# A change to a kernel

A Trainium2 kernel in Tile. Each change is traced through the code before it is run; then its result is given, and at the end why.

## The inputs

From the reference program:

~~~python
D_MODEL = 1024
BATCH = 1
SEQ = 256
DEPTH = 2
PLE_DIM = 256
NSA_HEADS = 8
NSA_HEAD_DIM = 64
NSA_GROUPS = 2
NSA_Q_PER_GROUP = NSA_HEADS // NSA_GROUPS
CMP_BLOCK = 32
CMP_STRIDE = 16
CMP_HIDDEN = 4 * NSA_HEAD_DIM
SLC_BLOCK = 64
N_SELECT = 16
WINDOW = 512
Q_BLOCK = 128
RET_HEADS = 4
RET_HEAD_DIM = 128
RET_CHUNK = 128
ROPE_BASE = 10000.0
D_FF = 4 * D_MODEL
EPS = 1e-6
MASK_VALUE = -1e30
FORCE_SCORE = 1e4
NSA_Q_W = NSA_HEADS * NSA_HEAD_DIM
NSA_KV_W = NSA_GROUPS * NSA_HEAD_DIM
NSA_GATE_W = 3 * NSA_HEADS
RET_W = RET_HEADS * RET_HEAD_DIM
IN_SPLITS = (NSA_Q_W, NSA_KV_W, NSA_KV_W, NSA_KV_W, NSA_KV_W, NSA_KV_W, NSA_KV_W, NSA_GATE_W,
             RET_W, RET_W, RET_W, RET_W, D_MODEL, D_MODEL)
D_IN = sum(IN_SPLITS)
N_META = 16
BLOCK = 128
PAD = BLOCK - N_META
ROPE_THETA = 10000.0
NORM_EPS = 1e-6
MASK_VALUE_2 = -1e30
MLA_HEADS = 8
MLA_Q_LORA = 256
MLA_KV_LORA = 128
MLA_NOPE = 64
MLA_ROPE = 32
MLA_V = 64
MLA_QK = MLA_NOPE + MLA_ROPE
SB_HEADS = 8
def setup_inputs(seed=0):
    out = dict(first_inputs(seed))
    for name, value in second_inputs(seed + 1).items():
        if name != "x":
            out[name + "_2"] = value
    return out
def setup_inputs(seed=0):
    import zlib
    import numpy as np
    out = dict(_drawn_inputs(seed))
    spreads = {}
    factors = {'nsa_q_norm': 4.635,
     'nsa_k_norm': 4.069,
     'cmp_pos_k': 8.0,
     'cmp_pos_v': 3.13,
     'norm_ple': 3.335,
     'ln1_g_2': 6.541,
     'mla_cq_norm_g_2': 8.0,
     'mla_ckv_norm_g_2': 8.0,
     'mla_q_norm_g_2': 8.0,
     'mla_k_norm_g_2': 8.0,
     'diff_q_norm_g_2': 8.0,
     'diff_k_norm_g_2': 8.0,
     'diff_lambda_2': 8.0,
     'diff_out_norm_g_2': 8.0,
     'gate_b_2': 8.0,
     'ln2_g_2': 3.762}
    for name, (base, spread) in spreads.items():
        noise = np.random.default_rng([zlib.crc32(name.encode()), seed]).standard_normal(out[name].shape)
        drawn = base * np.exp(spread * noise) if base else spread * noise
        out[name] = __import__('jax').numpy.asarray(drawn.astype(out[name].dtype))
    for name, factor in factors.items():
        out[name] = (out[name] * factor).astype(out[name].dtype)
    return out
~~~

## The kernel

This version passes the check below. Parts that the changes do not touch are left out, as marked.

~~~python
import math
from contextlib import ExitStack, nullcontext
import numpy as np
import concourse.bass as bass
import concourse.tile as tile
from concourse import mybir
F32 = mybir.dt.float32
F32R = mybir.dt.float32r
AF = mybir.ActivationFunctionType
ALU = mybir.AluOpType
AX = mybir.AxisListType
PSUM = bass.MemoryType.PSUM
P = 128
D = 1024
S = 256
T2 = 272
NM = 16
EPS = 1e-6
NEG = -1e30
def constants():
# ... lines 21 to 49 left out
    sc = 128.0 ** -0.5
# ... lines 51 to 61 left out
    for nm, half, d in (("d", 32, 64), ("m", 16, 32)):
# ... lines 63 to 86 left out
class Null:
    def __getattr__(self, n):
        return self
    def __call__(self, *a, **k):
        return self
    def __getitem__(self, i):
        return self
    def __enter__(self):
        return self
    def __exit__(self, *a):
        return False
# ... lines 98 to 125 left out
RAW, HILO = 3, 4
LN_EXP = 6
MIX = ("rh", "ev", "ev64", "vp")
class Kernel:
    def __init__(self, tc, A, C, out, ctx, plan=None, dbg=None):
        self.dry = plan is None
# ... lines 132 to 136 left out
        self.pend = []
# ... lines 138 to 142 left out
        self.hp = pool("hp", 1)
        self.ps = pool("ps", 2, space=PSUM)
# ... lines 145 to 147 left out
        self.half = self.cp.tile([P, 16], F32, name="mhalf")
        nc.vector.memset(self.half, -0.5)
    def c(self, name, rows=P):
        o, n = CAT[name]
        return self.cons1[:rows, o:o + n] if o < N1 else self.cons[:rows, o - N1:o - N1 + n]
    def acc(self, name="acc"):
        return self.ps.tile([P, 512], F32, name=name, tag="acc", bufs=4)
    def pt(self, name="pt"):
        return self.ps.tile([P, 512], F32, name=name, tag="t", bufs=2)
    def sx(self, name="sx"):
        return self.ps.tile([P, 512], F32, name=name, tag="s", bufs=2)
    def tt(self, out, a, b, op):
        self.nc.vector.tensor_tensor(out, a, b, op)
# ... lines 161 to 168 left out
    def small(self, n, name="sm"):
        return self.hp.tile([P, 16], F32, name=name, tag="sm", bufs=24)[:, :n]
    def rsqrt(self, ss, p, n, mul, add, out=None):
        nc = self.nc
        v = self.small(n)[:p]
        r = self.small(n)[:p] if out is None else out
        nc.vector.tensor_scalar(v, ss, mul, add, ALU.mult, ALU.add)
        nc.gpsimd.tensor_tensor(r, v, self.half[:p, :n], ALU.pow)
        return r
# ... lines 178 to 182 left out
    def mm3(self, out, l, r, start, stop):
        mm = self.nc.tensor.matmul
        mm(out, l[0], r[0], start=start, stop=False)
        mm(out, l[0], r[1], start=False, stop=False)
        mm(out, l[1], r[0], start=False, stop=stop)
    def wdma(self):
        j = self.ndma
        src, a, n = self.plan[j]
        raw = self.wp.tile([P, 1024], F32, name="raw", tag="raw", bufs=RAW)
# ... lines 192 to 194 left out
    def wsplit(self):
        j = self.nsplit
        _, a, n = self.plan[j]
        raw = self.raws.pop(j)
# ... lines 199 to 229 left out
        self.pend = [(n - 1, f) for n, f in self.pend]
# ... lines 231 to 235 left out
        ps = [bank(), bank()]
# ... lines 237 to 268 left out
        ps = {}
# ... lines 270 to 313 left out
    def hT(self):
        return [self.hp.tile([P, 8, T2], F32R, name=f"h{x}", tag=f"h{x}", bufs=1) for x in "hl"]
# ... lines 316 to 326 left out
    def gains(self, names):
        nc = self.nc
        n = sum(2 * (w // P) for _, w in names)
        rows = self.cp.tile([P, P], F32, name="grow", tag="grow")
        at = 0
        for nm, w in names:
            k = 2 * (w // P)
            nc.sync.dma_start(rows[at:at + k], self.A[nm].rearrange("l (a p) -> (l a) p", p=P))
            at += k
        g = self.cp.tile([P, n], F32, name="gcol", tag=names[0][0])
        pt = self.pt()
        nc.tensor.transpose(pt[:, :n], rows[:n], self.ident[:n, :n])
        nc.vector.tensor_copy(g, pt[:, :n])
        at = 0
        for nm, w in names:
            k = w // P
            self.gcol[nm] = [g[:, at + l * k:at + (l + 1) * k] for l in range(2)]
            at += 2 * k
    def put_T(self, src, t, c, dst, scale=None, raw=None):
        pt = self.pt()
# ... lines 347 to 357 left out
    def gained(self, x, t, c, g, dst, raw=None):
        cs = slice(c * 512, (c + 1) * 512)
        self.pend.append((0, lambda: self.put_T(x[t][:, cs], t, c, dst, g, raw)))
    def rowstat(self, x, t, want=("r", "rh")):
        nc = self.nc
        sq = self.sp.tile([P, D], F32, name="sq", tag="tmp4k", bufs=2)
        ss = self.small(1)
        nc.scalar.activation(sq, x[t], AF.Square, accum_out=ss)
        o = self.hp.tile([P, 8], F32, name="rst", tag="rst", bufs=6)
# ... lines 367 to 417 left out
    def heads_rstd(self, src, n, d, mul, add, out=None):
# ... lines 419 to 421 left out
        ss = self.small(n)
        nc.vector.tensor_reduce(ss, s, axis=AX.X, op=ALU.add)
        return self.rsqrt(ss, P, n, mul, add, out)
    def block1(self, i, x, h, st, consts, before_gate, finish):
        nc, A, ap, sp = self.nc, self.A, self.ap, self.sp
        T = range(2)
# ... lines 428 to 449 left out
        V = [ap.tile([P, 2, P], F32, name=f"vnsa{t}", tag=f"vnsa{t}") for t in T]
# ... lines 451 to 478 left out
        def rope_ev(nm):
            def ev(t, ps):
                v = ps.rearrange("p (h a d) -> p h a d", h=4, a=2)
                bc = lambda a: crt[t][:, a].unsqueeze(1).unsqueeze(1).to_broadcast([P, 4, 2, 64])
# ... lines 483 to 511 left out
        fill2 = chain(cg(1304, 512, rope_ev("q")), cg(1816, 512, rope_ev("k")), cg(2328, 512,
                      lambda t, ps: nc.scalar.mul(rv[t], ps, st[t]["r"])), cg(2840, 512, ev_rg))
        fill3 = chain(*[cg(3352 + D + c * 512, 512, ev_m(1, c)) for c in T])
# ... lines 515 to 519 left out
        def kv_prep():
            yield 2.0
            for t in T:
# ... lines 523 to 525 left out
                nc.scalar.copy(kvT[:, :, t * P:(t + 1) * P], pt.rearrange("p (a n) -> p a n", a=4))
            zz = []
            for o in range(2):
# ... lines 529 to 532 left out
                for hf in range(2):
                    pr = slice(hf * 64, hf * 64 + 64)
                    kv5 = kvT[pr, 2 * o:2 * o + 2].rearrange("p g (n j two) -> p g n j two", n=16, two=2)
                    for jh in range(2):
                        for gg in range(2):
                            nc.vector.tensor_tensor(
                                zb[pr, jh * 8:jh * 8 + 8, gg, 0:15].rearrange("p j n -> p n j"),
                                kv5[:, gg, jh:jh + 15, :, hf],
                                posT[pr, o, jh * 8:jh * 8 + 8].unsqueeze(1).to_broadcast([64, 15, 8]), ALU.add)
                self.split(zh, zl, zb.rearrange("p j g n -> p j (g n)"))
                zz.append((zh, zl))
                yield 2.6
            cm["zz"] = zz
        def qk_prep():
            yield 3.0
            for t in T:
# ... lines 549 to 551 left out
                nc.scalar.mul(kT[:, :, t * P:(t + 1) * P], pt[:, :256].rearrange("p (a n) -> p a n", a=2), gk)
# ... lines 553 to 555 left out
                nc.scalar.mul(qT[:, :, t * P:(t + 1) * P], pt.rearrange("p (a n) -> p a n", a=4), gq)
                yield 2.6
        def compress():
            ys = []
            for o, nm in ((0, "k"), (1, "v")):
                zh, zl = cm["zz"][o] if not self.dry else (Null(), Null())
                ps = self.acc()[:32, :256]
                for u in range(4):
                    w = self.wload(lambda A: A["cmp_w1_" + nm][i][u * 512:(u + 1) * 512].rearrange("(a p) n -> p a n", p=P), 4, 256)
                    for a in range(4):
# ... lines 566 to 572 stand in the diff
                nc.vector.tensor_scalar(u, u, 0.044715, 1.0, ALU.mult, ALU.add)
                self.tt(u, u, ps, ALU.mult)
                nc.scalar.activation(u, u, AF.Tanh, scale=math.sqrt(2.0 / math.pi))
                nc.vector.scalar_tensor_tensor(y, u, 1.0, ps, ALU.add, ALU.mult)
                ys.append(y)
# ... lines 578 to 583 left out
            nc.scalar.mul(yT.rearrange("p a b -> p (a b)"), pt[:, :P], 0.5)
# ... lines 585 to 590 left out
            nc.scalar.copy(vc, pc[:32, 64:128])
            s = sp.tile([32, 64], F32, name="sqc", tag="sqc", bufs=1)
            ss = self.small(1)[:32]
            nc.scalar.activation(s, pc[:32, :64], AF.Square, accum_out=ss)
            r = self.rsqrt(ss, 32, 1, 1.0 / 64, EPS)
            kd = sp.tile([32, 2, 64], F32, name="kcd", tag="kcd", bufs=1)
            nc.vector.tensor_scalar(kd, pc[:32, :64].unsqueeze(1).to_broadcast([32, 2, 64]), r, None, ALU.mult)
# ... lines 598 to 602 left out
            nc.scalar.mul(kcT, pt[:, :32], gk)
            vb = sp.tile([P, 8, 64], F32, name="vb", tag="vb", bufs=1)
            self.tt(vb, pt[:, 64:128].unsqueeze(1).to_broadcast([P, 8, 64]),
                    self.c("blk").unsqueeze(2).to_broadcast([P, 8, 64]), ALU.mult)
            cm["kcT"], cm["vb"] = kcT, vb
# ... lines 608 to 610 left out
            for t in T:
                sx = [self.sx() for _ in range(2)]
                for hd in range(8):
                    gr, hp = hd // 4, hd % 4
                    pr = slice(gr * 64, gr * 64 + 64)
                    nc.tensor.matmul(sx[gr][:, hp * 16:(hp + 1) * 16], qT[pr, hp, t * P:(t + 1) * P],
# ... lines 617 to 619 left out
                bc = lambda a: a.unsqueeze(2).to_broadcast([P, 8, 16])
                bh = lambda nm, n: self.c(nm)[:, t * 16:(t + 1) * 16].unsqueeze(1).to_broadcast([P, n, 16])
                for gr in range(2):
                    self.tt(e[:, gr * 4:gr * 4 + 4], sx[gr][:, :64].rearrange("p (h n) -> p h n", h=4), bh("cadd", 4), ALU.add)
                self.tt(e, e, bc(rq[t]), ALU.mult)
                nc.vector.tensor_reduce(m, e, axis=AX.X, op=ALU.max)
                self.tt(e, e, bc(m), ALU.subtract)
# ... lines 627 to 697 left out
        def nsa(ya):
            Ps, PTs, po = {}, {}, {}
            stt = {}
            def s_stage(hd):
                gr, hp = hd // 4, hd % 4
                pr = slice(gr * 64, gr * 64 + 64)
                Ps[hd], stt[hd] = [], []
                for t in T:
                    K = P * (t + 1)
# ... lines 707 to 711 left out
                    mx, nm, sm = (s_[:, 2 * a:2 * a + 2] for a in range(3)) if not self.dry else (Null(), Null(), Null())
# ... lines 713 to 720 left out
                    Ps[hd].append(pe)
                    stt[hd].append(s_)
            def n_stage(hd):
                for t in T:
# ... lines 725 to 728 left out
                    for br in range(2):
                        pe = Ps[hd][t][:, br]
                        if t:
                            nc.scalar.mul(pe, pe, rc[:, br:br + 1])
                        else:
                            nc.vector.tensor_scalar(pe, pe, rc[:, br:br + 1], None, ALU.mult)
            def t_stage(hd):
# ... lines 736 to 743 left out
                nc.scalar.copy(e0, p0.rearrange("p (b n) -> p b n", b=2))
                nc.vector.tensor_copy(e1, p1[:, :256].rearrange("p (b n) -> p b n", b=2))
                PTs[hd] = (e0, e1)
            def v_stage(hd):
# ... lines 748 to 754 left out
                for br in range(2):
                    nc.tensor.matmul(po[c][orow, :S], V[0][:, br, gs], e0[:, br], start=br == 0, stop=False, skip_group_check=True)
                    nc.tensor.matmul(po[c][orow, P:S], V[1][:, br, gs], e1[:, br], start=False, stop=False, skip_group_check=True)
                if hh:
                    nc.tensor.matmul(po[c][:, :S], cm["vb"][:, 2 * c:2 * c + 2].rearrange("p a d -> p (a d)") if not self.dry else Null(),
                                     cm["PcT"] if not self.dry else Null(), start=False, stop=True, skip_group_check=True)
                    self.split(ya[0][:, c], ya[1][:, c], po[c][:, :S])
            for s in range(10):
                if 1 <= s < 9:
                    n_stage(s - 1)
                if s < 8:
                    s_stage(s)
# ... lines 767 to 775 stand in the diff
            def ev(t, ps):
                d = mgb[t][:, c * 512:(c + 1) * 512]
                nc.vector.scalar_tensor_tensor(d, d, 1.0, ps, ALU.add, ALU.mult)
            return ev
        def up_a(t, c, ps):
            cs = slice(c * 512, (c + 1) * 512)
            d = mga[t][:, cs] if not self.dry else Null()
            nc.vector.scalar_tensor_tensor(d, d, 1.0, ps, ALU.add, ALU.mult)
            self.tt(d, d, mgb[t][:, cs], ALU.add)
            self.pend.append((0, lambda: self.put_T(d, t, c, self.dst_q(mT), 0.5)))
# ... lines 786 to 803 left out
        pp = [ap.tile([P, D], F32, name=f"pp{t}", tag=f"mg1{t}") for t in T]
        def ple(c):
            cs = slice(c * 512, (c + 1) * 512)
            return self.cols("w_ple", i, c * 512, 512, act(pT), lambda t, ps: nc.scalar.mul(pp[t][:, cs], ps, 0.5), False, 2, self.sx)
# ... lines 808 to 810 left out
        def res(t, c, ps):
            cs = slice(c * 512, (c + 1) * 512)
            self.tt(x[t][:, cs], ps, x[t][:, cs], ALU.add)
            self.gained(x, t, c, self.gcol["norm_mlp"][i], self.dst_h(h2))
# ... lines 815 to 821 left out
        def ev2(t, c, ps):
            cs = slice(c * 512, (c + 1) * 512)
            nc.vector.scalar_tensor_tensor(x[t][:, cs], ps, st2[t]["r2"], x[t][:, cs], ALU.mult, ALU.add)
            self.gained(x, t, c, self.gcol["norm_ple"][i], self.dst_q(h3))
# ... lines 826 to 837 left out
    def pairs(self, name, i, r0, c0, act, n, evict, nk, wd=(128, 128)):
        ps = [self.acc("pa")[:wd[m], :n] for m in range(2)]
# ... lines 840 to 863 left out
    def col_sums(self, acc, tiles, mul, add, out=None):
        nc = self.nc
        pt = self.pt()
        n = len(tiles)
        v = self.small(4) if out is None else out
        for j, (q0, nq) in enumerate(tiles):
            nc.tensor.matmul(pt[:nq, j:j + 1], acc[:, q0:q0 + nq], self.c("ones")[:, :1], start=True, stop=True)
        f = n - 2
        if f:
            nc.vector.memset(v[:, :1], 1.0)
            nc.vector.tensor_scalar(v[:NM, :1], pt[:NM, :1], mul, add, ALU.mult, ALU.add)
        nc.vector.tensor_scalar(v[:, f:n], pt[:, f:n], mul, add, ALU.mult, ALU.add)
        return v[:, :n]
    def power(self, v, n):
        r = self.small(n)
        self.nc.gpsimd.tensor_tensor(r, v, self.half[:, :n], ALU.pow)
        return r
    def bcast(self, cols, tiles, b):
        nc = self.nc
        pt = self.pt()
        n = tiles[-1][0] + tiles[-1][1]
        f = tiles[0][0]
        for j, (q0, nq) in enumerate(tiles):
            dg = self.bp.tile([P, P], F32, name="dg", tag="dg", bufs=2)
            nc.vector.tensor_scalar(dg[:nq, :nq], self.ident[:nq, :nq], cols[j][:nq], None, ALU.mult)
            nc.tensor.matmul(pt[:, q0:q0 + nq], self.c("ones")[:nq], dg[:nq, :nq], start=True, stop=True)
        nc.scalar.copy(b[:, f:n], pt[:, f:n])
    def rope_gained(self, dst, src, tab, n, half, p):
        nc = self.nc
        ab = self.s2.tile([P, 1024], F32, name="rab", tag="rab", bufs=1)
        a = ab[:p, :n * 2 * half].rearrange("p (n a d) -> p n a d", n=n, a=2)
        b = ab[:p, 512:512 + n * 2 * half].rearrange("p (n a d) -> p n a d", n=n, a=2)
        bc = lambda k: tab[:, k].unsqueeze(1).to_broadcast([p, n, 2, half])
        self.tt(a, src, bc(0), ALU.mult)
        self.tt(b, src, bc(1), ALU.mult)
        nc.gpsimd.tensor_tensor(dst[:, :, 0], a[:, :, 0], b[:, :, 1], ALU.subtract)
        nc.gpsimd.tensor_tensor(dst[:, :, 1], b[:, :, 0], a[:, :, 1], ALU.add)
    def rope_tables(self, pool, nm, cs, g, half):
        t = pool.tile([P, 3, 2, 2, half], F32, name=nm, tag=nm)
        for k, fn in enumerate(("cos", "sin")):
            self.nc.gpsimd.tensor_tensor(
                t[:, :, k], self.c(cs + fn).rearrange("p (j d) -> p j d", j=3).unsqueeze(2).to_broadcast([P, 3, 2, half]),
                g.rearrange("p (a d) -> p a d", a=2).unsqueeze(1).to_broadcast([P, 3, 2, half]), ALU.mult)
        return t
    def block2(self, i, xT, h, sqa, rows, last, h_next):
        nc, A, tc, hp, bp = self.nc, self.A, self.tc, self.hp, self.bp
        TL = [(0, 16), (16, 128), (144, 128)]
        QL = TL[1:] if last else TL
        f0 = QL[0][0]
        nq_ = T2 - f0
        QS = slice(f0, T2)
        OS = slice(0, nq_)
        x0 = 16 - f0
# ... lines 917 to 928 stand in the diff
        aT = lambda hh, ts: lambda k: (hh[0][:, k, ts], hh[1][:, k, ts])
        with ExitStack() as cx:
            ap = cx.enter_context(self.pool("a2", 1))
            sp = self.s2 = cx.enter_context(self.pool("s2", 2))
            gb = sp.tile([P, 4, 96], F32, name="gb", tag="sqm", bufs=1)
            for k, (nm, n) in enumerate((("mla_q_norm_g_2", 96), ("mla_k_norm_g_2", 96), ("diff_q_norm_g_2", 64), ("diff_k_norm_g_2", 64))):
# ... lines 935 to 939 left out
            for k, nm in enumerate(("mla_q_norm_g_2", "mla_k_norm_g_2")):
                nc.sync.dma_start(g96[:64, k:k + 1], A[nm][i][:64].unsqueeze(1))
            tabs = {("m", z): self.rope_tables(ap, "tm" + z, "m", gb[:, k, 64:96], 16) for k, z in enumerate("qk")}
            tabs.update({("d", z): self.rope_tables(ap, "td" + z, "d", gb[:, 2 + k, :64], 32) for k, z in enumerate("qk")})
# ... lines 944 to 950 left out
            nc.vector.tensor_scalar(ls[:, 3:4], ls[:, 2:3], -lam_init, None, ALU.add)
            nlam = ls[:, 3:4]
            gdo = ap.tile([P, 1], F32, name="gdo", tag="gdo")
# ... lines 954 to 962 stand in the diff
                return ev
            cq = ap.tile([P, 4, T2], F32, name="cq", tag="cq")
            cqh = [ap.tile([P, 4, T2], F32R, name=f"cq{e}", tag=f"cq{e}") for e in "hl"]
            kr = ap.tile([32, T2], F32, name="kr", tag="kr")
            sqq = bp.tile([P, T2], F32, name="sqq", tag="sqa", bufs=2)
            sqk = bp.tile([P, T2], F32, name="sqk", tag="sqk", bufs=1)
            def ev_cq(m, ps):
                self.tt(cq[:, m], ps, bc, ALU.mult)
                self.split(cqh[0][:, m], cqh[1][:, m], cq[:, m], gcq[:, m:m + 1])
                self.square_in(sqq, cq[:, m], m == 0)
            def ev_ckv(m, ps):
                if m == 0:
                    self.tt(cq[:, 2], ps, bc, ALU.mult)
                    self.split(cqh[0][:, 2], cqh[1][:, 2], cq[:, 2], gck[:, 0:1])
                    self.square_in(sqk, cq[:, 2], True)
                else:
                    self.tt(kr, ps, bc[:32], ALU.mult)
            late = []
            drain(win(0, lambda m, ps: late.append((m, ps))))
            g_ = win(256, ev_ckv, (128, 32))
# ... lines 983 to 990 left out
            def gate_evict(col0, dst):
                def ev(m, ps):
                    d = dst(m)
                    self.tt(d, ps, bc[:, QS], ALU.mult)
# ... lines 995 to 997 left out
            def gates(b, dst):
                return chain(*[win(3488 + b * D + p2 * 256, gate_evict(b * 8 + 2 * p2, lambda m, p2=p2: dst(2 * p2 + m)), ts=QS)
                               for p2 in range(4)])
            def gates_raw(b, dst):
                def ev(p2):
                    return lambda m, ps: self.tt(dst(2 * p2 + m), ps, bc[:, QS], ALU.mult)
                return chain(*[win(3488 + b * D + p2 * 256, ev(p2), ts=QS) for p2 in range(4)])
            mg = lambda k: th[:, k, OS]
            def branch(b, o, t, p2):
                def ev(m, ps):
# ... lines 1008 to 1012 left out
                    elif b == 2:
# ... lines 1014 to 1016 left out
            def natural_v(vT, name):
                V = [ap.tile([P, 512], F32, name=f"{name}{j}", tag=f"V{j}") for j in range(3)]
                for j, (q0, nq) in enumerate(TL):
# ... lines 1020 to 1033 stand in the diff
            def join(o, vb, aM, oX, c):
                pm = self.acc("pm")
                mm(pm[:, :nq_], vb[:, c * P:(c + 1) * P], aM, start=True, stop=True)
                if f0 == 0:
# ... lines 1038 to 1047 left out
            Vm = [ap.tile([P, 512], F32, name=f"Vm{j}", tag=f"V{j}") for j in range(3)]
            qsc = ap.tile([P, 2, 3, 8], F32, name="qsc", tag="qsc")
            vq_ = ap.tile([P, 4], F32, name="vq", tag="vq")
            def natural(fn, nkc, n, k0, evict, js):
                w = self.wload(fn, nkc, n)
                for j in js:
                    q0, nq = TL[j]
                    ps = self.acc("pn")[:nq, :n]
                    for a in range(nkc):
                        self.mm3(ps, tuple(c[:, k0 + a, q0:q0 + nq] for c in cqh), (w[0][:, a], w[1][:, a]), a == 0, a == nkc - 1)
                    evict(j, nq, ps)
                self.wdone()
            def mla_prep():
                J = [0, 1, 2]
                JQ = [j for j in J if isq(j)]
                vq = self.col_sums(sqq, TL, 96 * EPS / 256, 96 * EPS * EPS, vq_)
                rk = self.power(self.col_sums(sqk, TL, 1.0 / 128, EPS), 3)
# ... lines 1065 to 1067 left out
                for j, (q0, nq) in enumerate(TL):
                    nc.tensor.transpose(pt[:nq, j * 32:(j + 1) * 32], kr[:, q0:q0 + nq], self.ident[:32, :32])
                for j, (q0, nq) in enumerate(TL):
# ... lines 1071 to 1073 left out
                    self.rope_gained(krr[:nq, j:j + 1].rearrange("p n (a d) -> p n a d", a=2),
                                     src.unsqueeze(1).rearrange("p n (a d) -> p n a d", a=2), tabs["m", "k"][:nq, j], 1, 16, nq)
                    nc.vector.tensor_scalar(krs[:nq, j:j + 1], krs[:nq, j:j + 1], 1.0 / 96, EPS, ALU.mult, ALU.add)
                yield 2.8
                def ev_q(c0, n):
                    return lambda j, nq, ps: nc.scalar.copy(q96[j][:nq].rearrange("p h d -> p (h d)")[:, c0:c0 + n], ps)
                def ev_kv(hh):
                    def ev(j, nq, ps):
                        v = ps.rearrange("p (h a d) -> p h a d", h=4, a=2)
                        nc.scalar.mul(k96[j][:nq, hh * 4:hh * 4 + 4, :64], v[:, :, 0], rk[:nq, j:j + 1])
                        nc.scalar.mul(Vm[j][:nq, hh * 256:(hh + 1) * 256].rearrange("p (h d) -> p h d", h=4), v[:, :, 1], rk[:nq, j:j + 1])
                    return ev
                for hh in range(2):
                    natural(lambda A: A["mla_w_ukv_2"][i][:, hh * 512:(hh + 1) * 512].unsqueeze(1), 1, 512, 2, ev_kv(hh), J)
                uq = lambda c0, n: lambda A: A["mla_w_uq_2"][i][:, c0:c0 + n].rearrange("(a p) n -> p a n", p=P)
                work = [("k", j) for j in J] + [("q", j) for j in JQ]
                rs = {}
                def n1(w_):
# ... lines 1092 to 1096 left out
                    ss = self.small(8)[:nq]
# ... lines 1098 to 1113 left out
                def n3(w_):
                    z_, j = work[w_]
                    q0, nq = TL[j]
                    z, dst, g = (k96[j][:nq], mkT, g96[:96, 1:2]) if z_ == "k" else (q96[j][:nq], mqT, g96[:96, 0:1])
# ... lines 1118 to 1136 left out
            def sc_stage(q, k, z, m):
# ... lines 1138 to 1142 left out
                for j in js:
                    q0, nq = TL[j]
                    mm(ps[:nq, at[j]:at[j] + q0 + nq], q[:, q0:q0 + nq], k[:, :q0 + nq], start=True, stop=True)
                for j in js:
                    q0, nq = TL[j]
                    K = q0 + nq
# ... lines 1149 to 1151 left out
                sc = qsc[:, z, :, m]
# ... lines 1153 to 1155 left out
                for j in js:
                    q0, nq = TL[j]
# ... lines 1158 to 1175 left out
            def meta_T(PM, nh):
                pt = self.pt()
                aM = sp.tile([P, T2], F32, name="aM", tag="aM", bufs=1)[:nh * 16, :nq_]
                for j, (q0, nq) in enumerate(TL):
                    if isq(j):
                        nc.tensor.transpose(pt[:nh * 16, q0 - f0:q0 - f0 + nq], PM[j][:nq, :nh].rearrange("p h k -> p (h k)"), self.ident[:nq, :nq])
                nc.scalar.copy(aM, pt[:nh * 16, :nq_])
# ... lines 1183 to 1185 left out
            def mla_attn():
                PM = new_PM()
                oX = ap.tile([P, 4, S], F32, name="oX", tag="oX")
                vb = meta_v(Vm, 8, 64)
                E, EA = {}, {}
                for s in range(10):
                    if 1 <= s < 9:
# ... lines 1193 to 1195 left out
                        for j, o_, n_ in PARTS:
                            nq = TL[j][1]
# ... lines 1198 to 1204 left out
                    if 2 <= s:
# ... lines 1206 to 1212 left out
                        mm(po[pr, :S], Vm[1][:, vs], ea[:, :256], start=True, stop=False, skip_group_check=True)
                        mm(po[pr, P:S], Vm[2][:, vs], ea[:, 256:], start=False, stop=True, skip_group_check=True)
                        if hh:
                            nc.scalar.copy(oX[:, c], po[:, :S])
# ... lines 1217 to 1222 left out
                for c in range(4):
                    join(oA, vb, aM, oX, c)
            sq_ = ap.tile([P, 4, T2], F32, name="sbq", tag="cqh")
            sk_ = ap.tile([P, 4, T2], F32, name="sbk", tag="cql")
# ... lines 1227 to 1233 stand in the diff
                oX = ap.tile([P, 4, S], F32, name="oX", tag="oX")
                kbs = ap.tile([P, 784], F32, name="KB", tag="KB")
                KB = kbs[:, :512].rearrange("p (c n) -> p c n", c=4)
                nc.gpsimd.memset(KB, 0.0)
                for c in range(4):
                    for hh in range(2):
                        pr = slice(hh * 64, hh * 64 + 64)
                        nc.gpsimd.tensor_copy(KB[pr, c, (2 * c + hh) * 16:(2 * c + hh + 1) * 16], sk_[pr, c, :NM])
# ... lines 1242 to 1251 left out
                def pv(hd):
# ... lines 1253 to 1259 left out
                    mm(po[pr, :S], V[1][:, vs], ex[:, :256], start=True, stop=False, skip_group_check=True)
                    mm(po[pr, P:S], V[2][:, vs], ex[:, 256:], start=False, stop=True, skip_group_check=True)
                    if hh:
                        nc.scalar.copy(oX[:, c], po[:, :S])
                yield 1.4
                for s in range(10):
                    if s < 8:
# ... lines 1267 to 1269 left out
                        mm(x_[:, :256], sk_[pr, c, 16:144], sq_[pr, c, 16:272], start=True, stop=False, skip_group_check=True)
                        mm(x_[:, 256:], sk_[pr, c, 144:272], sq_[pr, c, 144:272], start=False, stop=False, skip_group_check=True)
# ... lines 1272 to 1277 left out
                    if s == 0:
                        for c in range(4):
                            mm(Y, KB[:, c], sq_[:, c, QS], start=c == 0, stop=False, skip_group_check=True)
                        if f0 == 0:
# ... lines 1282 to 1288 stand in the diff
                        mm(x_, self.c("ntri"), a, start=False, stop=False, skip_group_check=True)
                        mm(x_[:, 128:256], self.c("nall"), a[:, 256:], start=False, stop=True, skip_group_check=True)
                        if hd == 0:
                            mm(Y, self.c("bdtri"), sy, start=False, stop=False, skip_group_check=True)
# ... lines 1293 to 1297 left out
                    if 2 <= s:
                        hd = s - 2
                        nh = self.c("nallh")[:, 112 - 16 * hd:240 - 16 * hd]
                        mm(Y[:, x0:], nh, SS.pop(hd)[:, :256], start=False, stop=hd == 7, skip_group_check=True)
# ... lines 1302 to 1307 left out
                for c in range(4):
                    join(oB, vb, aM, oX, c)
            dT = {}
            dpre = {}
            def fill_diff():
# ... lines 1313 to 1326 stand in the diff
                    q0, nq = TL[j]
                    o = 0 if nm == "q" else 4
                    pt = self.pt()
                    for a in range(4):
                        nc.tensor.transpose(pt[:nq, a * P:(a + 1) * P], pre[:, o + a, q0:q0 + nq], self.ident)
                    pv = pt[:nq].rearrange("p (n d) -> p n d", n=8)
                    sq = sp.tile([P, 8, 96], F32, name="sqm", tag="sqm", bufs=1)[:nq, :, :64]
                    nc.scalar.activation(sq, pv, AF.Square)
                    ss = self.small(8)[:nq]
                    nc.vector.tensor_reduce(ss, sq, axis=AX.X, op=ALU.add)
                    z = zs[w_] = sp.tile([P, 8, 64], F32, name="dz", tag="pe2", bufs=5)[:nq]
# ... lines 1338 to 1346 stand in the diff
                    if nm == "k":
                        self.tt(zs[w_], zs[w_], rs[w_].unsqueeze(2).to_broadcast([nq, 8, 64]), ALU.mult)
                def n3(w_):
                    nm, j = work[w_]
                    q0, nq = TL[j]
                    z = zs.pop(w_)
# ... lines 1353 to 1355 left out
                    nc.scalar.copy(dT[nm][:, :, q0:q0 + nq], pt.rearrange("p (a n) -> p a n", a=4)[:, :, :nq])
# ... lines 1357 to 1365 left out
            def diff_attn(before_tail):
                V = natural_v(dpre["v"], "Vd")
                vb = meta_v(V, 4, P)
# ... lines 1369 to 1371 left out
                for s in range(6):
                    if 1 <= s < 5:
# ... lines 1374 to 1377 left out
                        for j, o_, n_ in PARTS:
                            nq = TL[j][1]
# ... lines 1380 to 1386 left out
                    if s < 4:
                        E[s] = []
                        for x in range(2):
                            E[s].append(sc_stage(dT["q"][x * 64:x * 64 + 64, s], dT["k"][x * 64:x * 64 + 64, s], 1, 2 * s + x))
                            yield 0.7
                    if 2 <= s:
# ... lines 1393 to 1396 left out
                        mm(po[:, :P], ea[:, :P], V[1][:, hs], start=True, stop=True)
                        mm(po[:, P:S], ea[:, P:2 * P], V[1][:, hs], start=True, stop=False)
                        mm(po[:, P:S], ea[:, 2 * P:], V[2][:, hs], start=False, stop=True)
                        nc.scalar.copy(oN_[:, 1:, hd], po[:, :S].rearrange("p (a n) -> p a n", a=2))
# ... lines 1401 to 1408 left out
                rs = {}
                for j, (q0, nq) in enumerate(TL):
# ... lines 1411 to 1422 left out
                    ss = self.small(4)[:nq]
# ... lines 1424 to 1482 left out
        def stat2():
# ... lines 1484 to 1486 left out
            if not last:
                self.pend.append((1, lambda: self.bcast([rr[:, j:j + 1] for j in range(3)], QL, bc2)))
        self.pend.append((1, stat2))
        with ExitStack() as cx:
# ... lines 1491 to 1514 left out
            else:
                xn = [up.tile([P, D], F32, name=f"xn{t}", tag=f"xn{t}") for t in range(2)]
                def nat(t, hf):
# ... lines 1518 to 1520 left out
                    nc.scalar.copy(xn[t][:, hf * 512:(hf + 1) * 512], pt)
                for t in range(2):
                    for hf in range(2):
                        self.pend.append((2 + 2 * t + hf, lambda t=t, hf=hf: nat(t, hf)))
# ... lines 1525 to 1530 left out
def program(K, C, stop=None):
# ... lines 1532 to 1535 left out
    with ExitStack() as cx:
        K.ap = cx.enter_context(K.pool("ap", 1))
        K.sp = cx.enter_context(K.pool("sp", 2))
        x = [K.ap.tile([P, D], F32, name=f"x{t}", tag=f"x{t}") for t in range(2)]
        for c in range(2):
# ... lines 1541 to 1547 stand in the diff
        nc.sync.dma_start(x[1], A["x"][0, P:])
        if not K.dry:
            K.wdma()
        K.cons1 = K.ap.tile([P, N1], F32, name="cons1", tag="cons1")
        st = {}
        for t in range(2):
            for c in range(2):
                K.gained(x, t, c, K.gcol["norm_mix"][0], K.dst_h(h0))
            K.flush()
            st[t] = K.rowstat(x, t, MIX)
        h = h0
        for i in range(2):
            nx = {"st": {}}
            def consts():
# ... lines 1562 to 1567 stand in the diff
                    return
                K.gains((("ln1_g_2", D), ("ln2_g_2", D), ("gate_b_2", 3 * D), ("mla_cq_norm_g_2", 256),
                         ("mla_ckv_norm_g_2", P), ("diff_out_norm_g_2", P)))
                for g in K.gcol["gate_b_2"]:
                    nc.gpsimd.tensor_scalar(g, g, 0.5, None, ALU.mult)
                nx["xT"] = K.hp.tile([P, 8, T2], F32, name="xT", tag="xT", bufs=1)
                mt = K.sp.tile([NM, D], F32, name="mt", tag="tmp4k", bufs=2)
                nc.sync.dma_start(mt, A["meta_tokens_2"])
                mg = K.sp.tile([P, 8, NM], F32, name="mgn", tag="tmp4k", bufs=2)
                pt = K.pt()
                for k in range(8):
                    nc.tensor.transpose(pt[:, k * 16:(k + 1) * 16], mt[:, k * P:(k + 1) * P], K.ident[:NM, :NM])
                v = pt[:, :P].rearrange("p (k n) -> p k n", k=8)
                nc.scalar.copy(nx["xT"][:, :, :NM], v)
                K.tt(mg, v, K.gcol["ln1_g_2"][0].unsqueeze(2).to_broadcast([P, 8, NM]), ALU.mult)
                K.split(nx["h"][0][:, :, :NM], nx["h"][1][:, :, :NM], mg)
# ... lines 1584 to 1591 stand in the diff
                    K.gained(x, t, c, K.gcol["ln1_g_2"][0], K.dst_h(nx["h"], 16), raw)
                else:
                    K.gained(x, t, c, K.gcol["norm_mix"][1], K.dst_h(nx["h"]))
                if c:
                    nx["st"][t] = K.rowstat(x, t, () if i else MIX)
            K.block1(i, x, h, st, consts, before_gate, finish)
            h, st = nx["h"], nx["st"]
            if stop == "one" or (stop == "first" and i):
                K.flush()
                for t in range(2):
                    nc.sync.dma_start(K.out[0, t * P:(t + 1) * P], x[t])
# ... lines 1603 to 1609 stand in the diff
            hB["h"] = K.hT()
            hB["sq"] = K.bp.tile([P, T2], F32, name="sqn", tag="sqa", bufs=2)
            return hB["h"], hB["sq"]
        K.block2(0, xT, h, None, rows, False, h_next)
        K.block2(1, xT, hB["h"], hB["sq"], None, True, None)
def body(tc, A, C, out, dbg=None, stop=None):
    with ExitStack() as ctx:
        dry = Kernel(Null(), A, Null(), Null(), ctx)
        program(dry, Null(), stop)
    with ExitStack() as ctx:
        program(Kernel(tc, A, C, out, ctx, dry.plan, dbg), C, stop)
_INS = ["x", "p", "norm_mix", "w_in", "nsa_q_norm", "nsa_k_norm", "cmp_pos_k", "cmp_pos_v", "cmp_w1_k", "cmp_w2_k",
        "cmp_w1_v", "cmp_w2_v", "w_up_nsa", "w_up_ret", "w_out", "norm_mlp", "w_ff1", "w_ff2", "norm_ple", "w_ple",
# ... lines 1623 to 1625 left out
def kernel(**inputs):
    import concourse.bacc as _bacc
    from concourse.bass_utils import run_bass_kernel_spmd as _run
# ... lines 1629 to 1636 left out
    out = nc.dram_tensor("out_0_dram", (1, S, D), F32, kind="ExternalOutput").ap()
# ... lines 1638 to 1641 left out
~~~

## The check

Each version is built for the chip and then run in the instruction-level simulator with its race detector on. The run must end, and the outputs must be finite and agree with the reference within bounds. A version can fail by a data race, a semaphore race, a deadlock, NaN or inf, wrong values, a read of memory that it has not written, or a refusal by the build. The simulator fills memory that was never written with NaN and refuses most reads of bytes that still belong to an earlier tile. Tile gives a tile its slot at its first write; tiles of one tag take their slots in the order in which the code first writes them, while other ready work may be reordered; a deadlock over slots is found when the kernel is built.

## Change 1, to the kernel above

~~~diff
--- before.py
+++ after.py
@@ -566,7 +566,7 @@
                         j = u * 4 + a
                         self.mm3(ps, (zh[:, j], zl[:, j]), (w[0][:, a], w[1][:, a]), j == 0, j == 15)
                     self.wdone()
-                    yield 2.6
+                    yield 2.0
                 u = sp.tile([32, 256], F32, name="gu", tag="e1", bufs=3)
                 y = sp.tile([32, 256], F32, name="gy", tag="e1", bufs=3)
                 nc.scalar.activation(u, ps, AF.Square)
@@ -767,9 +767,9 @@
                 if 2 <= s:
                     v_stage(s - 2)
                 if 1 <= s < 9:
-                    yield 1.2
+                    yield 1.0
                     t_stage(s - 1)
-                yield 2.6
+                yield 2.2
         act = lambda y: lambda k, t: (y[0][:, k, t * P:(t + 1) * P], y[1][:, k, t * P:(t + 1) * P])
         un = lambda nm: lambda u: lambda A: A[nm][i][u * P:(u + 1) * P].unsqueeze(1)
         def up_b(c):
@@ -917,12 +917,19 @@
         mm = nc.tensor.matmul
         isq = lambda j: TL[j] in QL
         bc = bp.tile([P, T2], F32, name="bc", tag="bc", bufs=2)
+        vr = bp.tile([P, 2, 4], F32, name="vr", tag="vr", bufs=2)
+        v0, r0 = vr[:, 0], vr[:, 1]
         if rows is not None:
-            self.pend.append((0, lambda: self.bcast(rows, TL, bc)))
+            nc.gpsimd.memset(vr, 1.0)
+            for k, part in enumerate(rows):
+                for j, (q0, nq) in enumerate(TL):
+                    nc.gpsimd.tensor_copy(vr[:nq, k, j:j + 1], part[j][:nq])
+            self.pend.append((0, lambda: self.bcast([r0[:, j:j + 1] for j in range(3)], TL, bc)))
         else:
             def stat():
-                r = self.power(self.col_sums(sqa, TL, 1.0 / D, EPS), 3)
-                self.pend.append((0, lambda: self.bcast([r[:, j:j + 1] for j in range(3)], TL, bc)))
+                v = self.col_sums(sqa, TL, 1.0 / D, EPS, v0)
+                nc.gpsimd.tensor_tensor(r0[:, :3], v, self.half[:, :3], ALU.pow)
+                self.pend.append((0, lambda: self.bcast([r0[:, j:j + 1] for j in range(3)], TL, bc)))
             self.pend.append((0, stat))
         hgb, gcq, gck, g2 = (self.gcol[nm][i] for nm in ("gate_b_2", "mla_cq_norm_g_2", "mla_ckv_norm_g_2", "ln2_g_2"))
         g_next = None if last else self.gcol["ln1_g_2"][i + 1]
@@ -954,9 +961,11 @@
             nc.gpsimd.tensor_scalar(gdo, self.gcol["diff_out_norm_g_2"][i], 1.0 - lam_init, None, ALU.mult)
             win = lambda c0, evict, wd=(128, 128), ts=slice(0, T2): self.pairs(
                 "w_in_2", i, 0, c0, aT(h, ts), ts.stop - ts.start, evict, 8, wd)
-            def ev_scaled(dst, base, sc=None):
+            def ev_scaled(dst, base, sc=None, raw=False):
                 def ev(m, ps):
-                    if sc is None:
+                    if raw:
+                        nc.scalar.copy(dst[:, base + m], ps)
+                    elif sc is None:
                         self.tt(dst[:, base + m], ps, bc, ALU.mult)
                     else:
                         nc.vector.scalar_tensor_tensor(dst[:, base + m], ps, sc, bc, ALU.mult, ALU.mult)
@@ -1020,14 +1029,13 @@
                     pt = self.pt()
                     for a in range(4):
                         nc.tensor.transpose(pt[:nq, a * P:(a + 1) * P], vT[:, a, q0:q0 + nq], self.ident)
-                    nc.scalar.copy(V[j][:nq], pt[:nq])
+                    nc.scalar.mul(V[j][:nq], pt[:nq], r0[:nq, j:j + 1])
                 return V
             def meta_v(V, nh, d):
-                pt = self.pt()
-                mm(pt[:nh * 16], self.c("rep", NM)[:, :nh * 16], V[0][:NM], start=True, stop=True)
                 vb = ap.tile([P, 512], F32, name="vb2", tag="vb2")
-                self.tt(vb[:nh * 16].rearrange("p (h d) -> p h d", h=nh), pt[:nh * 16].rearrange("p (h d) -> p h d", h=nh),
-                        self.c("blk8", nh * 16)[:, :nh].unsqueeze(2).to_broadcast([nh * 16, nh, d]), ALU.mult)
+                nc.gpsimd.memset(vb, 0.0)
+                for hd in range(nh):
+                    nc.gpsimd.dma_start(vb[hd * 16:(hd + 1) * 16, hd * d:(hd + 1) * d], V[0][:NM, hd * d:(hd + 1) * d])
                 return vb
             def outT(name):
                 return [ap.tile([P, 4, T2], F32R, name=f"{name}{e}", tag=f"oT{e}", bufs=2) for e in "hl"]
@@ -1227,7 +1235,7 @@
             vT = ap.tile([P, 4, T2], F32, name="vT", tag="cq")
             fill_sb = chain(*[win(416 + b * 256, ev_scaled(sq_, 2 * b, 0.125)) for b in range(2)],
                             *[win(928 + b * 256, ev_scaled(sk_, 2 * b)) for b in range(2)],
-                            *[win(1440 + b * 256, ev_scaled(vT, 2 * b)) for b in range(2)])
+                            *[win(1440 + b * 256, ev_scaled(vT, 2 * b, raw=True)) for b in range(2)])
             def sb_attn(oB):
                 V = natural_v(vT, "Vs")
                 vb = meta_v(V, 8, 64)
@@ -1282,7 +1290,7 @@
                             self.tt(Y[:, :NM], Y[:, :NM], self.c("smeta"), ALU.add)
                         soft(Y, sy)
                         nc.vector.scalar_tensor_tensor(sy, Y, 0.0, sy, ALU.max, ALU.add)
-                    yield 1.4
+                    yield 4.2 if s == 0 else 1.4
                     if 1 <= s < 9:
                         hd = s - 1
                         x_, a = X.pop(hd), SA[hd]
@@ -1313,14 +1321,17 @@
                 dpre["qk"] = pre = ap.tile([P, 8, T2], F32, name="dpre", tag="q96")
                 dpre["v"] = dv = ap.tile([P, 4, T2], F32, name="dvT", tag="k96")
                 for b in range(4):
-                    yield from win(1952 + b * 256, ev_scaled(pre, 2 * b))
+                    yield from win(1952 + b * 256, ev_scaled(pre, 2 * b, raw=True))
                 for b in range(2):
-                    yield from win(2976 + b * 256, ev_scaled(dv, 2 * b))
+                    yield from win(2976 + b * 256, ev_scaled(dv, 2 * b, raw=True))
             def diff_prep():
                 pre = dpre["qk"]
                 for nm, tg in (("k", "mkT"), ("q", "mqT")):
                     dT[nm] = ap.tile([P, 4, T2], F32, name="dT" + nm, tag=tg)
                 work = [(nm, j) for nm in "kq" for j in range(3) if nm == "k" or isq(j)]
+                ve = ap.tile([P, 8], F32, name="ve", tag="ve")
+                nc.gpsimd.tensor_scalar(ve[:, :3], v0[:, :3], EPS, None, ALU.mult)
+                nc.gpsimd.tensor_scalar(ve[:, 4:7], v0[:, :3], 64 * EPS, None, ALU.mult)
                 rs, zs = {}, {}
                 def n1(w_):
                     nm, j = work[w_]
@@ -1338,9 +1349,9 @@
                     self.rope_gained(z.rearrange("p n (a d) -> p n a d", a=2), pv.rearrange("p n (a d) -> p n a d", a=2),
                                      tabs["d", nm][:nq, j], 8, 32, nq)
                     if nm == "k":
-                        rs[w_] = self.rsqrt(ss, nq, 8, 1.0 / 64, EPS)
+                        rs[w_] = self.rsqrt(ss, nq, 8, 1.0 / 64, ve[:nq, j:j + 1])
                     else:
-                        self.rsqrt(ss, nq, 8, 1.0, 64 * EPS, qsc[:nq, 1, j])
+                        self.rsqrt(ss, nq, 8, 1.0, ve[:nq, 4 + j:5 + j], qsc[:nq, 1, j])
                 def n2(w_):
                     nm, j = work[w_]
                     nq = TL[j][1]
@@ -1541,7 +1552,7 @@
             nc.sync.dma_start(x[0][:, c * 512:(c + 1) * 512], A["x"][0, :P, c * 512:(c + 1) * 512])
             if c == 0:
                 nc.sync.dma_start(K.cons[:, :n_id], C[:, N1:N1 + n_id])
-                K.gains((("norm_mix", D), ("norm_mlp", D), ("norm_ple", D)))
+                K.gains((("norm_mix", D),))
             elif not K.dry:
                 K.wdma()
                 K.wdma()
@@ -1562,6 +1573,7 @@
                 if i == 0:
                     nc.sync.dma_start(K.cons1, C[:, :N1])
                     nc.sync.dma_start(K.cons[:, n_id:], C[:, N1 + n_id:])
+                    K.gains((("norm_mlp", D), ("norm_ple", D)))
             def before_gate():
                 nx["h"] = K.hT()
                 if i == 0:
@@ -1584,8 +1596,10 @@
                 ss = K.small(1)[:NM]
                 sq = K.sp.tile([NM, D], F32, name="sq", tag="tmp4k", bufs=2)
                 nc.scalar.activation(sq, mt, AF.Square, accum_out=ss)
-                nx["rm"] = K.hp.tile([P, 8], F32, name="rm", tag="rst", bufs=6)
-                K.rsqrt(ss, NM, 1, 1.0 / D, EPS, nx["rm"][:NM, 0:1])
+                rm = K.hp.tile([P, 8], F32, name="rm", tag="rst", bufs=6)
+                nx["rm"] = {"v": rm[:, 0:1], "r": rm[:, 1:2]}
+                nc.vector.tensor_scalar(rm[:NM, 0:1], ss, 1.0 / D, EPS, ALU.mult, ALU.add)
+                nc.gpsimd.tensor_tensor(rm[:NM, 1:2], rm[:NM, 0:1], K.half[:NM, :1], ALU.pow)
             def finish(t, c):
                 if i:
                     raw = nx["xT"][:, c * 4:c * 4 + 4, 16 + t * P:16 + (t + 1) * P]
@@ -1603,7 +1617,7 @@
                 return
         K.flush()
         xT = nx["xT"]
-        rows = [nx["rm"][:, 0:1], st[0]["r"], st[1]["r"]] if not K.dry else [Null()] * 3
+        rows = [[nx["rm"][n], st[0][n], st[1][n]] for n in "vr"] if not K.dry else [[Null()] * 3] * 2
     with ExitStack() as cx:
         K.bp = cx.enter_context(K.pool("bp", 1))
         def h_next():
~~~

### Trace

1. The hunks, in order.
- Hunks 1, 2 and 8 change `yield` weights in `compress`, `nsa` and `sb_attn`. These alter how generators interleave.
- Hunk 3 adds `vr` [P,2,4], tag "vr", bufs=2, pool `bp`, with views `v0` and `r0`. The layer-0 path fills it from `rows` on GpSimd. The layer-1 path fills it through `col_sums` and `pow`.
- Hunk 4 gives `ev_scaled` a `raw` mode, a ScalarE copy from PSUM.
- Hunk 5 makes `natural_v` scale by `r0`. `meta_v` drops the matmul, one `pt` tile and the `blk8` product, and gains a memset and SBUF-to-SBUF DMAs into `vb` (tag "vb2").
- Hunk 6 fills `vT` raw.
- Hunk 9 fills `pre` and `dv` raw, and adds `ve` [P,8], tag "ve".
- Hunk 10 makes `rsqrt` add a per-partition `ve` column.
- Hunks 11 and 12 move the `norm_mlp` and `norm_ple` gains into `consts()`.
- Hunk 13 makes `rm` hold v and r.
- Hunk 14 makes `rows` read `st[t]["v"]` and `st[t]["r"]`.

2. Who writes `st[t]["v"]`? After block 1, layer 1, `st` is `nx["st"]`, set by `K.rowstat(x, t, () if i else MIX)`, so `want=()`. The old code took `"r"` from that result. The lines of `rowstat` that build the dictionary (367 to 417) are left out, and the diff does not touch them, so whether the key "v" exists cannot be read. The dry pass skips the lookup through `[[Null()] * 3] * 2`. The lookup therefore first runs in the real build. This stays open.

3. Slot life of the `rst` tag, bufs=6. The first writes run in this order: 2 initial rowstats, 2 in `finish` of layer 0, `rm`, 2 in `finish` of layer 1. That is 7 tiles. The seventh takes the slot of the first, whose readers belong to layer 0. `rm` is the fifth, and the last two are sixth and seventh. All three are live together until the copies in block 2, which needs three slots of six. `rm` keeps its single allocation, so the count has not grown.

4. `vr` in layer 0. `nc.gpsimd.memset(vr, 1.0)` writes all 8 columns on 128 partitions. The copies then run for k = 0, 1 and j = 0, 1, 2.
- For j=0, nq=16, the source is `rm[:16, 0:1]` or `rm[:16, 1:2]`. Both are written by hunk 13 on `[:NM]`, which is 16 partitions.
- For j=1, 2, nq=128, the source is the rowstat columns.

All operands are SBUF and start at partition 0, so GpSimd may take them. Tile draws the write-after-write edge from the memset to the copies. Partitions 16 to 127 of column 0 keep 1.0, so `v0[:, :3]` is fully written and finite.

5. `vr` in layer 1. `col_sums(..., v0)` has n=3 and f=1. `nc.vector.memset(v[:, :1], 1.0)` covers column 0. `v[:NM, :1]` and `v[:, 1:3]` follow. The `pow` writes `r0[:, :3]`. Column 3 of both halves is never written. The readers are `v0[:, :3]`, `r0[:, j:j + 1]` and `r0[:nq, j:j + 1]` with j ≤ 2, so column 3 is not reached. Two tiles for two layers fit bufs=2.

6. `stat` is deferred through `self.pend`. Is `r0` read in program order before it is written? `bc` is built from `r0` inside the same chain. The `late` list holds the first evictions until `bc` exists. `natural_v` and `diff_prep` work on the outputs of the windows at columns 1440 and above, while the first `win(0, ...)` is drained at the top. `ev_scaled(sq_, ...)` in `fill_sb` reads `bc` ahead of the `vT` windows in the same chain. `r0` and `v0` are thus traced before `sb_attn`'s `natural_v`. `diff_prep` needs `dpre["qk"]` from `fill_diff`, far later than that flush. The flush line itself (983 to 990) is left out.

7. Values of V. In the old code, `vT = ps * bc` scaled token columns by r, then the transpose followed. Now `vT = ps` is transposed so tokens lie on partitions, then `nc.scalar.mul(V[j][:nq], pt[:nq], r0[:nq, j:j + 1])` applies r.
- For j=0 the tokens are 0 to 15.
- For j=1 they are 16 to 143.
- For j=2 they are 144 to 271.

Column j of `r0` is r for that tile. The product is the same. Both callers, `vT` and `dpre["v"]`, are switched to raw, so no double scaling occurs. `Vm` goes through `natural`, not `natural_v`. The scale is an fp32 SBUF column on ScalarE reading PSUM, which is a legal operand form.

8. Values of the diff q and k norm. Let u be raw and r = v^(-1/2). The old k was r·u·(r²·ss/64 + EPS)^(-1/2). This equals u·(ss/64 + EPS·v)^(-1/2), which matches `ve[:, :3] = v0·EPS`. The old q scale times r is (ss + 64·EPS·v)^(-1/2), which matches `ve[:, 4:7]`. The index `4 + j` runs 4 to 6 and avoids the unwritten columns 3 and 7. `tensor_scalar(v, ss, mul, add, ...)` now mixes an immediate with one fp32 pointer scalar. The Trainium skill, "DVE: scalar operands, raw-bit mode, write accounting and state across instructions", states that an immediate is fp32 whatever the other scalar's dtype, so the mix is an allowed form. `ss` and `ve` both start at partition 0.

9. `meta_v`. The old result was row (hd, k) holding V[0][k] in column block hd and zero elsewhere.
- For nh=8, d=64: hd=0 writes `vb[0:16, 0:64]`, hd=3 writes `vb[48:64, 192:256]`, and hd=7 writes `vb[112:128, 448:512]`.
- For nh=4, d=128: hd=3 writes `vb[48:64, 384:512]`.

All lie inside [128,512]. The memset zeroes the rest, including partitions 64 to 127, so every byte `join` reads is written. Partition starts such as 16 and 48 are reached by DMA, where dim 0 carries the partition. Both sides are F32 SBUF, so no cast and no PSUM is involved. The eight destinations are disjoint, and Tile orders each after the memset and before the `join` matmul. The source `V[0][:NM]` is fully written. The removed `pt` lowers pressure on tag "t". With tag "vb2" at one slot, the next memset waits on the previous `join`, which is traced earlier.

10. Gains. The tag is `names[0][0]`, so "norm_mlp" is a new tag. Its n is 16 + 16 = 32, and `norm_mix` has n=16. `rows[:n]` is fully loaded in each call. `gcol["norm_mlp"]` is looked up inside `res` and `ev2` when they are called, late in `block1`. The call site of `consts()` is left out. It also loads `cons1`, which `self.c` reads during attention, so it precedes `res`. The "grow" tile is reused after its transpose, which was traced earlier.

11. Yield weights and space. The weights change interleaving, and with it the allocation order of the "acc" tag. The driver is left out, so a slot deadlock cannot be traced. The stage order within each generator is unchanged. Growth is a few padded small tiles (`vr` twice, `ve`), and the total cannot be formed.

12. Weighing. No printed line shows a fault. The algebra of steps 7 and 8 holds, and every new read has a writer. The open points, by when they would be met, are the "v" key of `rowstat` at build, then a slot cycle from the new weights. The riskiest new access is the set of DMAs into `vb` at 16-partition offsets. It is closed by `nc.gpsimd.memset(vb, 0.0)` and the in-range disjoint slices. The forecast is a pass.

Verdict before the run: it passes the check (chance of passing: 66 in 100).

### Result

The version passed the check.

## Why change 1 passed

A near version read memory that it had not written, or went out of bounds:

~~~text
RuntimeError: Attempt to read data for sbuf tensor vr_8768 (id: 1400) accessed memory that's potentially conflicting with
  - x0_78 (line 1549, 
~~~

From that version to this one:

~~~diff
--- before.py
+++ after.py
@@ -921,4 +921,5 @@
         v0, r0 = vr[:, 0], vr[:, 1]
         if rows is not None:
+            nc.gpsimd.memset(vr, 1.0)
             for k, part in enumerate(rows):
                 for j, (q0, nq) in enumerate(TL):
~~~

The weak place is `vr` on the layer-0 path. The copies `nc.gpsimd.tensor_copy(vr[:nq, k, j:j + 1], part[j][:nq])` follow `TL`, whose first tile has nq=16. Column 0 of `v0` and `r0` is therefore written on partitions 0 to 15 only, and 112 partitions get nothing.

Most readers stay within `[:nq]`: `cols[j][:nq]` in `bcast` and `r0[:nq, j:j + 1]` in `natural_v`. The two lines that fill `ve` read `v0[:, :3]` on all 128 partitions. `nc.gpsimd.memset(vr, 1.0)` writes those bytes first.

The near version lacks that line. Its message names a read of `vr_8768` in conflict with `x0_78`: the `bp` pool opens after `ap` closes, so the unwritten bytes still belonged to `x0`. The message, as far as it is printed, names no instruction; the reader is likely `tensor_scalar(ve[:, :3], v0[:, :3], EPS, ...)`.

The deciding rule is the check's, shown by the message: for most reads, every byte a read covers must be written under the tile's own name, even if the result goes unused. `ve[:nq, j:j + 1]` never consumes those partitions, so harm on a chip is unlikely (not run).

On the layer-1 path, `nc.vector.memset(v[:, :1], 1.0)` in `col_sums` closes the same gap.

The trace in hindsight. Step 4 decided it: the memset leaves `v0[:, :3]` fully written. Step 12 ranked the `vb` DMAs riskiest; the near run broke at `vr`.

Step 1 miscounts. "Hunks 1, 2 and 8" should be 1, 2 and 7; its hunks 9 to 14 are 8 to 13, and "Hunk 14" does not exist. Step 4's "hunk 13" is 12.

The result settles the "v" key (step 2) and the slot cycle (step 11). Steps 6 and 10 rested on left-out flush and `consts()` call sites. Step 10 also misnames one lookup: `res` reads `gcol["norm_mlp"]`, but `ev2` reads `gcol["norm_ple"]`; the order it argues is unaffected. Step 3's "7 tiles" counts printed allocations only; `st2[t]["r2"]` likely comes from further `rowstat` calls.

To carry over. When a new statistics tile is filled per token tile with `[:nq]` slices and one tile is shorter than 128, list every reader that takes `[:, ...]` on all partitions and find the write that covers the remainder, on each branch that fills the tile.
